# A change to a kernel

A Trainium2 kernel in Tile. Each change is traced through the code before it is run; then its result is given, and at the end why.

## The inputs

From the reference program:

~~~python
D_MODEL = 1024
BATCH = 1
SEQ = 256
DEPTH = 1
DEC_BATCH = 1
DEC_SEQ = 1024
PAST_LEN = 512
GRID_W = 64
HEAD_DIM_A = 64
WIDTH_A = D_MODEL
N_HEADS_A = WIDTH_A // (2 * HEAD_DIM_A)
HEAD_DIM_B = 64
WIDTH_B = D_MODEL
N_HEADS_B = WIDTH_B // HEAD_DIM_B
LORA_R = 64
D_MIX = WIDTH_A + WIDTH_B
D_SHIFT = 3 * WIDTH_B + 4 * LORA_R
D_IN = 4 * WIDTH_A + D_SHIFT + WIDTH_B
Q_BLOCK = 128
ROPE_BASE = 10000.0
NORM_EPS = 1e-6
SUBLN_EPS = 1e-5
LNX_EPS = 64e-5
kernel_name = 'hymba_diffattn_rwkv7_prefix_dit'
F32 = jnp.float32
_first_inputs = setup_inputs
_narrow_inputs = setup_inputs
~~~

The reference program's inputs, by name, type and shape:

~~~text
x_prompt: float32 [1, 256, 1024]
x_sample: float32 [1, 1024, 1024]
cache_k: float32 [1, 1, 512, 8, 2, 64]
cache_v: float32 [1, 1, 512, 8, 128]
state_rwkv: float32 [1, 1, 2, 16, 64, 64]
c: float32 [1, 1024]
c_ctx: float32 [1024]
norm_g: float32 [1, 1024]
w_ada: float32 [1, 1024, 3072]
b_ada: float32 [1, 3072]
w_in: float32 [1, 1024, 8448]
lam_q1: float32 [1, 64]
lam_k1: float32 [1, 64]
lam_q2: float32 [1, 64]
lam_k2: float32 [1, 64]
subln_g: float32 [1, 128]
shift_mu: float32 [1, 2, 3328]
decay_w0: float32 [1, 2, 1024]
decay_w2: float32 [1, 2, 64, 1024]
iclr_a0: float32 [1, 2, 1024]
iclr_a2: float32 [1, 2, 64, 1024]
k_k: float32 [1, 1024]
k_a: float32 [1, 1024]
r_k: float32 [1, 16, 64]
lnx_g: float32 [1, 1024]
lnx_b: float32 [1, 1024]
w_out: float32 [1, 2048, 1024]
final_g: float32 [1024]
~~~

## The kernel

This version passes the check below. Parts that the changes do not touch are left out, as marked.

~~~python
import math
from contextlib import ExitStack
import numpy as np
import concourse.bass as bass
import concourse.tile as tile
from concourse import mybir
from concourse._compat import with_exitstack
F32 = mybir.dt.float32
F32R = mybir.dt.float32r
AF = mybir.ActivationFunctionType
ALU = mybir.AluOpType
AX = mybir.AxisListType
PSUM = bass.MemoryType.PSUM
DRAM = bass.MemoryType.DRAM
P = 128
D = 1024
KD = D // P
TL = 1024
TP = 256
T = TL + TP
NT = T // P
# ... lines 22 to 24 left out
H = 8
HD = 64
HB = 16
LR = 64
CH = 32
SEG = 256
NC = SEG // CH
COL_Q, COL_K, COL_V, COL_GA = 0, D, 2 * D, 3 * D
COL_R, COL_KB, COL_VB, COL_LORA, COL_GB = 4 * D, 5 * D, 6 * D, 7 * D, 7 * D + 4 * LR
CHUNKS = ((0, 512), (512, 512), (1024, 256))
UP = T + 3
DECAY = math.exp(-0.5)
# ... lines 37 to 42 stand in the diff
    return t + 1 if t < TL else t + 2
@with_exitstack
def tile_kernel(ctx: ExitStack, tc: tile.TileContext, i: dict, o: dict, heads=H, phases=3):
    nc = tc.nc
    dram = ctx.enter_context(tc.tile_pool(name="dram", bufs=1, space=DRAM))
    kp = ctx.enter_context(tc.tile_pool(name="kp", bufs=1))
    s = {}
    def scratch(name, shape):
        s[name] = dram.tile(shape, F32, tag=name, name=name)
    scratch("qhi", [D, T])
    scratch("qlo", [D, T])
    scratch("khi", [D, NK])
# ... lines 55 to 62 stand in the diff
    scratch("n2", [HB, T])
    scratch("oT", [2 * D, T])
# ... lines 65 to 70 stand in the diff
    neglam = kp.tile([P, 1], F32, name="neglam")
    subg = kp.tile([P, 1], F32, name="subg")
    lnh = kp.tile([P, 2, 8], F32, name="lnh")
    with ExitStack() as p1:
        hp = p1.enter_context(tc.tile_pool(name="hp", bufs=1))
# ... lines 76 to 91 left out
        gs = hp.tile([P, KD, 2], F32, name="gs")
# ... lines 93 to 98 left out
        wp = p1.enter_context(tc.tile_pool(name="wp", bufs=2))
        psg = p1.enter_context(tc.tile_pool(name="psg", bufs=3, space=PSUM))
        with ExitStack() as p0:
            sp = p0.enter_context(tc.tile_pool(name="sp", bufs=1))
            xp = p0.enter_context(tc.tile_pool(name="xp", bufs=2))
            pst = p0.enter_context(tc.tile_pool(name="pst", bufs=2, space=PSUM))
# ... lines 105 to 174 left out
            ss = sp.tile([P, NT], F32, name="ss")
# ... lines 176 to 190 left out
                    pt = pst.tile([P, 512], F32, tag="pt", name=f"pt{g0}_{k}")
# ... lines 192 to 201 left out
        for dst, src, m, a in ((ka2[:, 0, :], "k_a", 0.5, 0.0), (ka2[:, 1, :], "k_a", -0.5, 1.0),
                               (lnh[:, 0, :], "lnx_g", 0.5, 0.0), (lnh[:, 1, :], "lnx_b", 0.5, 0.0)):
# ... lines 204 to 207 left out
        wcs = ap.tile([P, 8, 5, 2, NC], F32, name="wcs")
# ... lines 209 to 220 left out
            whi = wp.tile([P, KD, P], F32R, tag="whi", name=f"whi_{nm}")
            wlo = wp.tile([P, KD, P], F32R, tag="wlo", name=f"wlo_{nm}")
# ... lines 223 to 292 left out
            td = ap.tile([P, T], F32, tag="td", name=f"td{p}{d}")
# ... lines 294 to 324 left out
        def products(p, d, r, k, kn, wx, td, ta):
            st = -1 if d else 1
            for c0 in range(0, T // CH, NC):
                sg = c0 // NC
                it = 0 if sg == 4 else (4 - sg if d else 1 + sg)
                tk = slice(c0 * CH, (c0 + NC) * CH)
                v3 = lambda x: x[:, tk].rearrange("p (c t) -> p c t", t=CH)
                ra = ap.tile([P, NC, HD], F32, tag="ra", name=f"ra{p}{d}{c0}", bufs=2)
                bk = ap.tile([P, NC, HD], F32, tag="bk", name=f"bk{p}{d}{c0}", bufs=1)
                rv, av = ra[:, ::st, 0:CH], ra[:, ::st, CH:HD][:, :, ::st]
                kv, bv = bk[:, ::st, 0:CH], bk[:, ::st, CH:HD][:, :, ::st]
                wv_ = wx[:, c0:c0 + NC]
# ... lines 337 to 343 stand in the diff
                nc.gpsimd.tensor_tensor(ta[:, tk], ta[:, tk], k[:, tk], op=ALU.mult)
                nc.gpsimd.tensor_tensor(kv, v3(ta), v3(td), op=ALU.mult)
                km = ap.tile([P, NC, P], F32, tag="km", name=f"km{p}{d}{c0}", bufs=1)
# ... lines 347 to 352 left out
                pt = psm.tile([P, NC // 2, P], F32, tag="psm", name=f"ptk{p}{d}{c0}")
                for c in range(0, NC, 2):
                    nc.tensor.transpose(pt[:, c // 2, :], bk[:, c:c + 2], ident)
                for e in range(2):
# ... lines 357 to 363 stand in the diff
            yield padded(u)
            k = shift(u, COL_KB + p * P, f"k{p}")
# ... lines 366 to 394 left out
            kn = ap.tile([P, T], F32, tag="kn", name=f"kn{p}")
# ... lines 396 to 484 left out
        for n, (c0, gen, nm) in enumerate(plan):
# ... lines 486 to 493 left out
        nw = heads * 10
        for h in range(2):
            nc.sync.dma_start(s["wc"][:, 0:nw, h, :], wcs[64 * h:64 * h + 64, 0:heads].rearrange("r p i d c -> r (p i d) c"))
# ... lines 497 to 535 stand in the diff
        return SEG * (sg if d == 0 else 3 - sg)
    def rsq(x, scale, eps, nm):
        n = x.shape[1]
        r = wk.tile([P, 8], F32, tag="rsq", name=f"rsq{nm}", bufs=2)[:, 0:n]
        e = nc.gpsimd
        if scale != 1.0 or eps != 0.0:
            e.tensor_scalar(x, x, scale, eps, op0=ALU.mult, op1=ALU.add)
        e.tensor_tensor(r, x, nhalf[:, 0:n], op=ALU.pow)
        e.tensor_tensor(x, x, r, op=ALU.mult)
# ... lines 545 to 562 stand in the diff
        n = 32 * len(grp)
# ... lines 564 to 571 stand in the diff
        e = nc.gpsimd
        e.memset(tt[:n], 0.0)
        e.memset(tt.rearrange("p s t -> p (s t)")[:n, 0:CH * CH:CH + 1], 1.0)
        for t in range(CH - 1):
            j, w = t + 1, CH - 1 - t
            mv = tmp[:n, 0:j * w].rearrange("p (j w) -> p j w", w=w)
# ... lines 578 to 690 stand in the diff
                                    ident[0:64, 0:64])
            nc.scalar.copy(fo, px[0:64, 0:256].rearrange("p (d k) -> p d k", d=2))
# ... lines 693 to 737 stand in the diff
    def load_q(h, g):
        n0, n = QG[g]
        c = slice(n0, n0 + n)
# ... lines 741 to 746 left out
    def load_k(h, g):
# ... lines 748 to 753 left out
        src = s["khi"][h * P:(h + 1) * P, c].rearrange("(m r) k -> r m k", m=2)
# ... lines 755 to 758 left out
    def load_v(h, g):
        k0, n = KC[g]
        z = "s" if g == 3 else ""
        vk = ap.tile([P, n // P, P], F32, tag="vk" + z, name=f"vk_{h}_{g}", bufs=1 if g == 3 else 4)
# ... lines 763 to 795 stand in the diff
            q = qs[h, qb // 4][m].bitcast(F32R)
            rows = slice(64 * m, 64 * m + 64)
            qc = slice(qb % 4 * P, qb % 4 * P + P)
            kn = B["kn"]
            nk = len(B["ch"])
            ka, kl, _ = ks[h, B["ch"][c]]
# ... lines 802 to 806 left out
            nc.vector.tensor_scalar(pm[:, c * 512:c * 512 + kn], sc, -0.125, mn[:, c - 1:c] if c else None, op0=ALU.mult,
                                    op1=ALU.min, accum_out=mn[:, c:c + 1])
            if c < nk - 1:
# ... lines 810 to 820 stand in the diff
            nk = len(B["ch"])
            l = B["l"]
            b = qb % 4
            ns = 1 if nk == 1 else ES
# ... lines 825 to 830 left out
        def combine(n, c):
            B = st[n]
            v = slice(512 * c, 512 * c + B["kn"])
            a = B["p"][0][:, v]
            nc.vector.scalar_tensor_tensor(a, B["p"][1][:, v], B["cc"], a, op0=ALU.mult, op1=ALU.add)
        def trans(n, c):
# ... lines 837 to 859 stand in the diff
            nt = B["kn"] // P
            last = len(B["ch"]) - 1
            for t in range(nt):
                nc.tensor.matmul(po, B["aT"][c][:, t * P:(t + 1) * P], vk[:, t, :],
                                 start=(c == 0 and t == 0), stop=(c == last and t == nt - 1))
# ... lines 865 to 888 stand in the diff
            nc.gpsimd.tensor_tensor(f, f, sg, op=ALU.add)
# ... lines 890 to 905 stand in the diff
        for g in range(4):
# ... lines 907 to 911 left out
        for n in range(NB + 2):
# ... lines 913 to 916 left out
            if new:
                h, qb = blocks[n]
                nk = 1 if qb >= 8 else 3
                if qb % 4 == 0:
                    ob = ap.tile([P, 4, P], F32, tag="ob", name=f"ob{h}_{qb}", bufs=2)
                    l = ap.tile([P, 2, 4], F32, tag="l", name=f"l{h}_{qb}", bufs=2)
                    ss = ap.tile([P, 4], F32, tag="oss", name=f"oss{h}_{qb}", bufs=2)
                st[n] = {"ch": (3,) if qb >= 8 else (0, 1, 2), "kn": 256 if qb >= 8 else 512, "p": (pbuf[n % 2], pbuf[2]), "aT": [],
# ... lines 925 to 933 stand in the diff
                        load_v(h + 1, 0)
                    if qb == 5:
                        load_q(h + 1, 0)
# ... lines 937 to 959 stand in the diff
                yield cost
            for c in range(nk, kp_ - 1):
                combine(p, c + 1)
            if new and h + 1 < heads:
# ... lines 964 to 967 left out
                if qb == 9:
# ... lines 969 to 1056 stand in the diff
    nc.vector.tensor_scalar(x, x, scale, eps, op0=ALU.mult, op1=ALU.add)
    nc.scalar.activation(r, x, AF.Sqrt)
    nc.vector.reciprocal(r, r)
    nc.vector.tensor_tensor(x, x, r, op=ALU.mult)
# ... lines 1061 to 1112 stand in the diff
OUT = (("y_prompt", (1, TP, D)), ("y_sample", (1, TL, D)), ("new_k", (1, 1, TP, H, 2, HD)),
       ("new_v", (1, 1, TP, H, 2 * HD)), ("new_s", (1, 1, 2, HB, HD, HD)))
def constants():
    f = np.float32
    inv = (f(10000.0) ** (-np.arange(16, dtype=f) / f(16))).astype(f)
# ... lines 1118 to 1122 left out
        pos = (tok // HD if d < 32 else tok % HD).astype(f)
# ... lines 1124 to 1160 left out
~~~

## The check

Each version is built for the chip and then run in the instruction-level simulator with its race detector on. The run must end, and the outputs must be finite and agree with the reference within bounds. A version can fail by a data race, a semaphore race, a deadlock, NaN or inf, wrong values, a read of memory that it has not written, or a refusal by the build. The simulator fills memory that was never written with NaN and refuses most reads of bytes that still belong to an earlier tile. Tile gives a tile its slot at its first write; tiles of one tag take their slots in the order in which the code first writes them, while other ready work may be reordered; a deadlock over slots is found when the kernel is built.

## Change 1, to the kernel above

~~~diff
--- before.py
+++ after.py
@@ -37,6 +37,11 @@
 LAM_INIT = 0.2
 RATE = 1.0
 ES = 2
+TBUF = 3
+YBUF = 1
+NDEL = 6
+ODEL = 8
+PDEL = 14
 PV_A = (("norm_g", 8), ("b_ada", 24), ("shift_mu", 52), ("decay_w0", 16), ("iclr_a0", 16), ("k_k", 8))
 PV_B = (("k_a", 8), ("r_k", 8), ("lnx_g", 8), ("lnx_b", 8), ("subln_g", 1))
 def upos(t):
@@ -55,8 +60,8 @@
     scratch("klo", [D, NK])
     scratch("va", [H, T, P])
     scratch("ga", [D, T])
-    scratch("ra", [H, 5, HD, 2, 2, NC * HD])
-    scratch("kt", [H, 5, HD, 2, 2, NC * P])
+    scratch("ra", [H, 5, 2, HD, 2, 2, NC // 2 * HD])
+    scratch("kt", [H, 5, 2, HD, 2, 2, NC // 2 * P])
     scratch("vb", [T, D])
     scratch("bv", [D, T])
     scratch("gb", [D, T])
@@ -65,6 +70,7 @@
     scratch("wc", [HD, 8 * 5 * 2, 2, NC])
     scratch("gate", [2, D])
     scratch("y", [2, T, D])
+    scratch("acc", [T, D])
     gate_d = s["gate"]
     ident = kp.tile([P, P], F32, name="ident")
     nc.sync.dma_start(ident, i["ident"])
@@ -337,7 +343,8 @@
                 nc.vector.tensor_tensor(rv, v3(r), wv_[:, :, 1 - d:1 - d + CH], op=ALU.mult)
                 nc.vector.scalar_tensor_tensor(av, v3(k), pc("k_k", p), wv_[:, :, d:d + CH], op0=ALU.mult, op1=ALU.mult)
                 for h in range(2):
-                    nc.sync.dma_start(s["ra"][p, it, :, h, d], ra[64 * h:64 * h + 64].rearrange("r c x -> r (c x)"))
+                    nc.sync.dma_start(s["ra"][p, it, :, :, h, d].rearrange("f r y -> r f y"),
+                                      ra[64 * h:64 * h + 64].rearrange("r (f c) x -> r f (c x)", f=2))
                 nc.vector.scalar_tensor_tensor(bv, v3(ta), 1.0, v3(kn), op0=ALU.add, op1=ALU.mult)
                 nc.vector.scalar_tensor_tensor(bv, bv, -0.5, v3(td), op0=ALU.mult, op1=ALU.mult)
                 nc.gpsimd.tensor_scalar(ta[:, tk], ta[:, tk], ka2[:, 0, p:p + 1], ka2[:, 1, p:p + 1], op0=ALU.mult, op1=ALU.add)
@@ -357,7 +364,8 @@
                     for h in range(2):
                         nc.scalar.copy(km[64 * h:64 * h + 64, e:NC:2, 0:HD], pt[64 * e:64 * e + 64, :, 64 * h:64 * h + 64])
                 for h in range(2):
-                    nc.sync.dma_start(s["kt"][p, it, :, h, d], km[64 * h:64 * h + 64].rearrange("r c x -> r (c x)"))
+                    nc.sync.dma_start(s["kt"][p, it, :, :, h, d].rearrange("f r y -> r f y"),
+                                      km[64 * h:64 * h + 64].rearrange("r (f c) x -> r f (c x)", f=2))
         def b_k(p):
             rows = slice(p * P, (p + 1) * P)
             u = ut(f"u_k{p}")
@@ -497,39 +505,36 @@
     if phases >= 2:
         with ExitStack() as p2:
             mix_phase(p2, tc, i, o, s, ident, dram, neglam, subg, lnh, heads)
-    if phases >= 3:
-        with ExitStack() as p3:
-            out_phase(p3, tc, i, o, s)
 def mix_phase(ctx, tc, i, o, s, ident, dram, neglam, subg, lnh, heads):
     nc = tc.nc
-    cp = ctx.enter_context(tc.tile_pool(name="cp", bufs=1))
-    wk = ctx.enter_context(tc.tile_pool(name="wk", bufs=1))
-    ap = ctx.enter_context(tc.tile_pool(name="at", bufs=1))
-    pss = ctx.enter_context(tc.tile_pool(name="pss", bufs=3, space=PSUM))
+    op = ctx.enter_context(tc.tile_pool(name="op", bufs=1))
     psx = ctx.enter_context(tc.tile_pool(name="psx", bufs=1, space=PSUM))
     pst = ctx.enter_context(tc.tile_pool(name="pst2", bufs=2, space=PSUM))
-    ctx.enter_context(tc.manual_schedule())
+    cw = ctx.enter_context(ExitStack())
+    cp = cw.enter_context(tc.tile_pool(name="cp", bufs=1))
+    wk = cw.enter_context(tc.tile_pool(name="wk", bufs=1))
+    aw_ = cw.enter_context(ExitStack())
+    ap = aw_.enter_context(tc.tile_pool(name="at", bufs=1))
+    pss = aw_.enter_context(tc.tile_pool(name="pss", bufs=2, space=PSUM))
     lanes = [x for x in range(2) if x < heads]
     items = {x: [(p, g) for p in range(x, heads, 2) for g in range(-1, 4)] for x in lanes}
     n_item = len(items[0])
+    n_half = 2 * n_item
+    HN = NC // 2
     bank = [psx.tile([P, 512], F32, name=f"bank{x}") for x in range(2)]
-    ysb = {(x, n): cp.tile([P, NC, HD], F32, name=f"ys{x}{n}") for x in lanes for n in range(2)}
-    wcs = cp.tile([HD, 8, 5, 2, 2, NC], F32, name="wcs")
-    nc.sync.dma_start(wcs[:, 0:heads].rearrange("r p i d h c -> r (p i d h c)"),
-                      s["wc"][:, 0:10 * heads].rearrange("r x h c -> r (x h c)"))
+    yb = psx.tile([P, 512], F32, name="yb")
     nhalf = cp.tile([P, 8], F32, name="nhalf")
     nc.gpsimd.memset(nhalf, -0.5)
     slots = {}
-    Tbs = [cp.tile([P, 2, NC, CH], F32, name=f"Tb{n}") for n in range(2)]
     for x in lanes:
         for n in range(2):
-            L = cp.tile([P, 2, 2, NC, P], F32, name=f"L{x}{n}")
-            R = cp.tile([P, 2, NC, P], F32, name=f"R{x}{n}")
+            L = cp.tile([P, 2, 2, HN, P], F32, name=f"L{x}{n}")
+            R = cp.tile([P, HN, 2, P], F32, name=f"R{x}{n}")
             for h in range(2):
                 for d in range(2):
                     nc.vector.tensor_copy(L[0:64, h, d, :, 0:64],
-                                          ident[0:64, 0:64].unsqueeze(1).broadcast_to([HD, NC, HD]))
-            slots[x, n] = (L, R, Tbs[n])
+                                          ident[0:64, 0:64].unsqueeze(1).broadcast_to([HD, HN, HD]))
+            slots[x, n] = (L, R)
     def tok0(sg, d):
         if sg < 0:
             return TL
@@ -545,18 +550,19 @@
         e.tensor_tensor(x, x, r, op=ALU.mult)
         e.tensor_scalar(x, x, -0.5, 1.5, op0=ALU.mult, op1=ALU.add)
         e.tensor_tensor(x, x, r, op=ALU.mult)
-    def load_item(m):
+    def load_half(j):
+        m, f = j // 2, j % 2
         for x in lanes:
             p, sg = items[x][m]
-            L, R, Tb = slots[x, m % 2]
+            L, R = slots[x, j % 2]
             nc.sync.dma_start(L[64:128].rearrange("r h d c y -> r (h d c y)"),
-                              s["kt"][p, sg + 1].rearrange("r h d y -> r (h d y)"))
+                              s["kt"][p, sg + 1, f].rearrange("r h d y -> r (h d y)"))
             nc.sync.dma_start(L[0:64, :, :, :, 64:128].rearrange("r h d c y -> r (h d c) y"),
-                              s["ra"][p, sg + 1].rearrange("r h d (c y) -> r (h d c) y", y=HD))
+                              s["ra"][p, sg + 1, f].rearrange("r h d (c y) -> r (h d c) y", y=HD))
             for d in range(2):
-                t0 = tok0(sg, d)
-                src = s["vb"][t0:t0 + SEG, p * P:(p + 1) * P].rearrange("(c t) v -> t c v", t=CH)
-                nc.sync.dma_start(R[64:96, d], src[:, ::-1] if d else src)
+                t0 = tok0(sg, d) + P * (1 - f if d else f)
+                src = s["vb"][t0:t0 + P, p * P:(p + 1) * P].rearrange("(c t) v -> t c v", t=CH)
+                nc.sync.dma_start(R[64:96, :, d, :], src[:, ::-1] if d else src)
     tds = {}
     def inverse(b):
         grp = [(x, m) for x in lanes for m in (2 * b, 2 * b + 1) if m < n_item]
@@ -564,8 +570,9 @@
         aw = wk.tile([P, CH, CH], F32, tag="aw", name=f"aw{b}")
         for g, (x, m) in enumerate(grp):
             p, sg = items[x][m]
-            kt = s["kt"][p, sg + 1, CH:HD].rearrange("t h d (c y) -> (h d c) t y", y=P)
-            nc.sync.dma_start(aw[32 * g:32 * g + 32], kt[:, :, 96:128])
+            for f in range(2):
+                kt = s["kt"][p, sg + 1, f, CH:HD].rearrange("t h d (c y) -> (h d c) t y", y=P)
+                nc.sync.dma_start(aw[32 * g + 16 * f:32 * g + 16 * f + 16], kt[:, :, 96:128])
         yield
         tt = wk.tile([P, CH, CH], F32, tag="tt", name=f"tt{b}")
         tmp = wk.tile([P, CH * CH // 4], F32, tag="tmp", name=f"tmp{b}")
@@ -578,113 +585,128 @@
             e.tensor_tensor(mv, aw[:n, t:t + 1, t + 1:CH].broadcast_to([n, j, w]),
                             tt[:n, 0:j, t:t + 1].broadcast_to([n, j, w]), op=ALU.mult)
             e.tensor_tensor(tt[:n, 0:j, t + 1:CH], tt[:n, 0:j, t + 1:CH], mv, op=ALU.add)
-            if t % 2:
-                yield
-        td = dram.tile([P, CH, CH], F32, tag=f"td{b % 2}", name=f"td{b}")
+            yield
+        td = dram.tile([CH, P, CH], F32, tag=f"td{b % 2}", name=f"td{b}")
         tds[b] = (td, {(x, m): g for g, (x, m) in enumerate(grp)})
-        yield
-        nc.sync.dma_start(td[:n].rearrange("p s t -> p (s t)"), tt[:n].rearrange("p s t -> p (s t)"))
-    def load_inv(m):
+        nc.gpsimd.dma_start(td[:, 0:n].rearrange("s u t -> u s t"), tt[:n])
+    Tbs = {}
+    def load_inv(j):
+        m, f = j // 2, j % 2
         td, grp = tds[m // 2]
         for x in lanes:
-            g = grp[x, m]
-            Tb = slots[x, m % 2][2]
-            for h in range(2):
-                r, q = 32 * g + 16 * h, 64 * x + 32 * h
-                nc.sync.dma_start(Tb[q:q + 32].rearrange("s d c t -> s (d c) t"), td[r:r + 16].rearrange("c s t -> s c t"))
-    sts, fins = {}, {}
-    def load_state(x, p):
-        st = wk.tile([HD, 2, P], F32, tag="st", name=f"st{p}", bufs=2)
-        for d in range(2):
-            nc.sync.dma_start(st[:, d, :].rearrange("v (h k) -> v h k", h=2),
-                              i["state_rwkv"][0, 0, d, 2 * p:2 * p + 2].rearrange("h v k -> v h k"))
-        sts[p] = st
+            u = 32 * grp[x, m] + 16 * f
+            Tb = cp.tile([P, 16, CH], F32, tag="Tb", name=f"Tb{x}_{j}", bufs=TBUF)
+            for q in range(3):
+                nc.sync.dma_start(Tb[32 * q:32 * q + 32].rearrange("s u t -> s (u t)"),
+                                  td[:, u:u + 16].rearrange("s u t -> s (u t)"))
+            Tbs[x, j] = Tb
+    def prep(j, x):
+        L = slots[x, j % 2][0]
+        Tb = Tbs.pop((x, j))
+        Lv = L[0:96].rearrange("p h d c y -> p (h d c) y")[:, :, 96:128]
+        At = cp.tile([P, 16, CH], F32, tag="At", name=f"At{x}_{j}", bufs=2)
+        nc.vector.transpose(At[0:96], Lv)
+        pp = pst.tile([P, 512], F32, tag="pt", name=f"pp{x}_{j}")
+        for u in range(16):
+            for q in range(3):
+                r = slice(32 * q, 32 * q + 32)
+                nc.tensor.matmul(pp[r, 32 * u:32 * u + 32], At[r, u, :], Tb[r, u, :], start=True, stop=True,
+                                 tile_position=(32 * q, 32 * q))
+        nc.scalar.copy(Lv, pp[0:96].rearrange("p (u t) -> p u t", t=CH))
+    sts, fins, wcs = {}, {}, {}
+    def load_pairs(m):
+        p0 = items[0][m][0]
+        n = len(lanes)
+        w = wk.tile([HD, 2, 5, 2, 2, NC], F32, tag="wc", name=f"wc{p0}", bufs=2)
+        nc.sync.dma_start(w[:, 0:n].rearrange("r p i d h c -> r (p i d h c)"),
+                          s["wc"][:, 10 * p0:10 * (p0 + n)].rearrange("r x h c -> r (x h c)"))
+        for x in lanes:
+            p = p0 + x
+            wcs[p] = w[:, x]
+            st = wk.tile([HD, 2, P], F32, tag="st", name=f"st{p}", bufs=2)
+            for d in range(2):
+                nc.sync.dma_start(st[:, d, :].rearrange("v (h k) -> v h k", h=2),
+                                  i["state_rwkv"][0, 0, d, 2 * p:2 * p + 2].rearrange("h v k -> v h k"))
+            sts[p] = st
     def start_item(x, m):
         p, sg = items[x][m]
-        R = slots[x, m % 2][1]
+        R = slots[x, 0][1]
         if sg == -1:
-            nc.gpsimd.memset(R[0:64, :, 0, :], 0.0)
-            load_state(x, p)
+            nc.gpsimd.memset(R[0:64, 0], 0.0)
         if sg == 0:
-            ensure("pt", 2)
-            px = pst.tile([P, 512], F32, tag="pt", name=f"pst{p}")
-            recycle("pt", 2, None)
+            px = bank[x]
             for g in range(4):
                 nc.tensor.transpose(px[0:64, 64 * g:64 * g + 64], sts[p][:, g // 2, 64 * (g % 2):64 * (g % 2) + 64],
                                     ident[0:64, 0:64])
-            nc.scalar.copy(R[0:64, :, 0, :], px[0:64, 0:256].rearrange("p (d v) -> p d v", d=2))
-    def step(m, k, fill):
-        zs = {}
+            nc.scalar.copy(R[0:64, 0], px[0:64, 0:256].rearrange("p (d v) -> p d v", d=2))
+    ysb = {}
+    def step(j, k, fill):
+        m, f = j // 2, j % 2
+        c = HN * f + k
         for x in lanes:
-            L, R, Tb = slots[x, m % 2]
+            L, R = slots[x, j % 2]
             for d in range(2):
                 for h in range(2):
-                    q = 64 * x + 32 * h
-                    nc.tensor.matmul(bank[x][q:q + 32, 256 + 64 * d:320 + 64 * d], L[0:96, h, d, k, 96:128],
-                                     R[0:96, d, k, 64 * h:64 * h + 64], start=True, stop=True, tile_position=(0, q))
-            zs[x] = wk.tile([P, P], F32, tag=f"zs{x}", name=f"zs{x}_{m}_{k}", bufs=2)
-            nc.scalar.copy(zs[x][64 * x:64 * x + 64], bank[x][64 * x:64 * x + 64, 256:384])
+                    u = 64 + 32 * h
+                    nc.tensor.matmul(bank[x][u:u + 32, 64 * d:64 * d + 64], L[0:96, h, d, k, 96:128],
+                                     R[0:96, k, d, 64 * h:64 * h + 64], start=True, stop=True, tile_position=(0, u))
+            for h in range(2):
+                u = 64 + 32 * h
+                nc.scalar.copy(R[96:128, k, :, 64 * h:64 * h + 64],
+                               bank[x][u:u + 32, 0:128].rearrange("p (d v) -> p d v", d=2))
         fill(0)
         for x in lanes:
-            L, R, Tb = slots[x, m % 2]
-            for d in range(2):
-                for h in range(2):
-                    q, u = 64 * x + 32 * h, 64 + 32 * h
-                    nc.tensor.matmul(bank[x][u:u + 32, 64 * d:64 * d + 64], Tb[q:q + 32, d, k, :],
-                                     zs[x][q:q + 32, 64 * d:64 * d + 64], start=True, stop=True, tile_position=(q, u))
-            for h in range(2):
-                u = 64 + 32 * h
-                nc.scalar.copy(R[96:128, :, k, 64 * h:64 * h + 64],
-                               bank[x][u:u + 32, 0:128].rearrange("p (d v) -> p d v", d=2))
-        fill(1)
-        for x in lanes:
             p, sg = items[x][m]
-            L, R, Tb = slots[x, m % 2]
+            L, R = slots[x, j % 2]
             for h in range(2):
                 for d in range(2):
-                    c = 64 * (2 * d + h)
-                    nc.tensor.matmul(bank[x][0:64, c:c + 64], L[:, h, d, k, 0:64], R[:, d, k, 64 * h:64 * h + 64],
+                    o_ = 64 * (2 * d + h)
+                    nc.tensor.matmul(bank[x][0:64, o_:o_ + 64], L[:, h, d, k, 0:64], R[:, k, d, 64 * h:64 * h + 64],
                                      start=True, stop=True)
             dst = None
-            if k < NC - 1:
-                dst = R[0:64, :, k + 1, :]
+            if k < HN - 1:
+                dst = R[0:64, k + 1]
+            elif f == 0:
+                dst = slots[x, (j + 1) % 2][1][0:64, 0]
             elif sg == -1:
                 fins[p] = wk.tile([HD, 2, P], F32, tag="fin", name=f"fin{p}", bufs=2)
                 dst = fins[p]
             elif sg < 3:
-                dst = slots[x, (m + 1) % 2][1][0:64, :, 0, :]
+                dst = slots[x, (j + 1) % 2][1][0:64, 0]
             if dst is not None:
-                w = wcs[:, p, sg + 1, :, :, k:k + 1].broadcast_to([HD, 2, 2, HD])
+                w = wcs[p][:, sg + 1, :, :, c:c + 1].broadcast_to([HD, 2, 2, HD])
                 nc.vector.tensor_tensor(dst.rearrange("p d (h v) -> p d h v", h=2),
                                         bank[x][0:64, 0:256].rearrange("p (d h v) -> p d h v", d=2, h=2), w, op=ALU.mult)
+        fill(1)
         for x in lanes:
-            L, R, Tb = slots[x, m % 2]
-            c = 384 + 64 * (k % 2)
+            L, R = slots[x, j % 2]
+            if c == 0:
+                ysb[x, m] = cp.tile([P, NC, HD], F32, tag=f"ys{x}", name=f"ys{x}_{m}", bufs=YBUF)
+            o_ = 128 * x + 64 * (c % 2)
             for h in range(2):
                 for d in range(2):
                     q = 64 * h + 32 * d
-                    nc.tensor.matmul(bank[x][q:q + 32, c:c + 64], L[:, h, d, k, 64:96], R[:, d, k, 64 * h:64 * h + 64],
+                    nc.tensor.matmul(yb[q:q + 32, o_:o_ + 64], L[:, h, d, k, 64:96], R[:, k, d, 64 * h:64 * h + 64],
                                      start=True, stop=True, tile_position=(0, q))
-            if k % 2:
-                nc.scalar.copy(ysb[x, m % 2][:, k - 1:k + 1, :], bank[x][:, 384:512].rearrange("p (c v) -> p c v", v=HD))
-        fill(2)
+        if c % 2:
+            for x in lanes:
+                nc.scalar.copy(ysb[x, m][:, c - 1:c + 1, :], yb[:, 128 * x:128 * x + 128].rearrange("p (c v) -> p c v", v=HD))
     def store_y(m):
         for x in lanes:
             p, sg = items[x][m]
+            y = ysb.pop((x, m))
             for h in range(2):
                 for d in range(2):
                     q = 64 * h + 32 * d
                     t0 = tok0(sg, d)
                     dst = s["y"][d, t0:t0 + SEG, p * P + 64 * h:p * P + 64 * h + 64].rearrange("(c t) v -> t c v", t=CH)
-                    nc.sync.dma_start(dst[:, ::-1] if d else dst, ysb[x, m % 2][q:q + 32])
+                    nc.sync.dma_start(dst[:, ::-1] if d else dst, y[q:q + 32])
     def finals(m):
         for x in lanes:
             p, sg = items[x][m]
             if sg != -1:
                 continue
-            ensure("pt", 2)
-            px = pst.tile([P, 512], F32, tag="pt", name=f"pfin{p}")
-            recycle("pt", 2, None)
+            px = bank[x]
             fo = wk.tile([HD, 2, P], F32, tag="st", name=f"fo{p}", bufs=2)
             for g in range(4):
                 nc.tensor.transpose(px[0:64, 64 * g:64 * g + 64], fins[p][:, g // 2, 64 * (g % 2):64 * (g % 2) + 64],
@@ -693,45 +715,46 @@
             for d in range(2):
                 nc.sync.dma_start(o["new_s"][0, 0, d, 2 * p:2 * p + 2].rearrange("h v k -> v h k"),
                                   fo[:, d, :].rearrange("v (h k) -> v h k", h=2))
-    def norm(p):
+    def norm(p, g0):
         rows = slice(p * P, (p + 1) * P)
         NG, nt = 4, 256
         v3 = lambda a: a.rearrange("p t (h v) -> p (t h) v", h=2)
         bc = lambda a: a.unsqueeze(2).broadcast_to([P, NG, HD])
-        for g0 in (8, 0, 2, 4, 6):
-            nm = f"{p}_{g0}"
-            cols = slice(g0 * P, g0 * P + nt)
-            y = [wk.tile([P, 2, P], F32, tag=f"y{d}", name=f"y{d}{nm}", bufs=1) for d in range(2)]
-            for d in range(2):
-                nc.sync.dma_start(y[d], s["y"][d, cols, rows].rearrange("(t p) v -> p t v", p=P))
-            gb = wk.tile([P, nt], F32, tag="gb", name=f"gb{nm}", bufs=1)
-            bv = wk.tile([P, nt], F32, tag="bv", name=f"bv{nm}", bufs=1)
-            nc.sync.dma_start(gb, s["gb"][rows, cols])
-            nc.sync.dma_start(bv, s["bv"][rows, cols])
-            yield
-            m = wk.tile([P, NG], F32, tag="m", name=f"m{nm}", bufs=2)
-            r = wk.tile([P, NG], F32, tag="r", name=f"r{nm}", bufs=2)
-            nc.gpsimd.tensor_tensor(y[0], y[0], y[1], op=ALU.add)
-            yield
-            nc.vector.tensor_reduce(m, v3(y[0]), op=ALU.add, axis=AX.X)
-            nc.vector.tensor_scalar(m, m, 1.0 / HD, None, op0=ALU.mult)
-            nc.gpsimd.tensor_tensor(v3(y[0]), v3(y[0]), bc(m), op=ALU.subtract)
-            yield
-            nc.scalar.activation(y[1], y[0], AF.Square)
-            yield
-            nc.vector.tensor_reduce(r, v3(y[1]), op=ALU.add, axis=AX.X)
-            rsq(r, 1.0 / HD, 64e-5, f"ln{nm}")
-            nc.gpsimd.tensor_tensor(v3(y[0]), v3(y[0]), bc(r), op=ALU.mult)
-            yield
-            ensure("pt", 2)
-            px = pst.tile([P, 512], F32, tag="pt", name=f"pyt{nm}")
-            recycle("pt", 2, None)
-            for t in range(2):
-                nc.tensor.transpose(px[:, t * P:(t + 1) * P], y[0][:, t, :], ident)
-            nc.vector.scalar_tensor_tensor(bv, px[:, 0:nt], lnh[:, 0, p:p + 1], bv, op0=ALU.mult, op1=ALU.add)
-            nc.vector.scalar_tensor_tensor(bv, bv, lnh[:, 1, p:p + 1], gb, op0=ALU.add, op1=ALU.mult)
-            yield
-            nc.sync.dma_start(s["oT"][D + p * P:D + (p + 1) * P, cols], bv)
+        nm = f"{p}_{g0}"
+        cols = slice(g0 * P, g0 * P + nt)
+        y = [wk.tile([P, 2, P], F32, tag=f"y{d}", name=f"y{d}{nm}", bufs=1) for d in range(2)]
+        for d in range(2):
+            nc.sync.dma_start(y[d], s["y"][d, cols, rows].rearrange("(t p) v -> p t v", p=P))
+        gb = wk.tile([P, nt], F32, tag="gb", name=f"gb{nm}", bufs=1)
+        bv = wk.tile([P, nt], F32, tag="bv", name=f"bv{nm}", bufs=1)
+        nc.sync.dma_start(gb, s["gb"][rows, cols])
+        nc.sync.dma_start(bv, s["bv"][rows, cols])
+        yield
+        yield
+        m = wk.tile([P, NG], F32, tag="m", name=f"m{nm}", bufs=2)
+        r = wk.tile([P, NG], F32, tag="r", name=f"r{nm}", bufs=2)
+        nc.gpsimd.tensor_tensor(y[0], y[0], y[1], op=ALU.add)
+        yield
+        yield
+        nc.vector.tensor_reduce(m, v3(y[0]), op=ALU.add, axis=AX.X)
+        nc.vector.tensor_scalar(m, m, 1.0 / HD, None, op0=ALU.mult)
+        nc.gpsimd.tensor_tensor(v3(y[0]), v3(y[0]), bc(m), op=ALU.subtract)
+        yield
+        yield
+        nc.scalar.activation(y[1], y[0], AF.Square)
+        yield
+        nc.vector.tensor_reduce(r, v3(y[1]), op=ALU.add, axis=AX.X)
+        rsq(r, 1.0 / HD, 64e-5, f"ln{nm}")
+        nc.gpsimd.tensor_tensor(v3(y[0]), v3(y[0]), bc(r), op=ALU.mult)
+        for _ in range(NDEL):
+            yield
+        px = yb[:, 256:512]
+        for t in range(2):
+            nc.tensor.transpose(px[:, t * P:(t + 1) * P], y[0][:, t, :], ident)
+        nc.vector.scalar_tensor_tensor(bv, px[:, 0:nt], lnh[:, 0, p:p + 1], bv, op0=ALU.mult, op1=ALU.add)
+        nc.vector.scalar_tensor_tensor(bv, bv, lnh[:, 1, p:p + 1], gb, op0=ALU.add, op1=ALU.mult)
+        yield
+        nc.sync.dma_start(s["oT"][D + p * P:D + (p + 1) * P, cols], bv)
     QG = ((0, 512), (512, 512), (1024, 256))
     KC = ((0, 512), (512, 512), (1024, 512), (1536, 256))
     qs, ks = {}, {}
@@ -763,33 +786,9 @@
         src = i["cache_v"][0, 0, :, h] if g == 0 else s["va"][h, k0 - PAST:k0 - PAST + n]
         nc.sync.dma_start(vk, src.rearrange("(t p) d -> p t d", p=P))
         ks[h, g][2] = vk
-    queue = []
-    def later_act(f):
-        h = [f]
-        queue.append(h)
-        return h
-    def drain(k=None, upto=None):
-        while queue:
-            if upto is not None and not any(q is upto for q in queue):
-                return
-            if upto is None and k is not None:
-                if k == 0:
-                    return
-                k -= 1
-            queue.pop(0)[0]()
-    ring = {}
-    def recycle(tag, n, h):
-        r = ring.setdefault(tag, [])
-        r.append(h)
-        if len(r) > n:
-            r.pop(0)
-    def ensure(tag, n):
-        r = ring.get(tag, [])
-        if len(r) >= n and r[0] is not None:
-            drain(upto=r[0])
     def attention():
         blocks = [(h, qb) for h in range(heads) for qb in range(NT)]
-        st, grp = {}, {}
+        st = {}
         def scores(n, m, c):
             h, qb = blocks[n]
             B = st[n]
@@ -810,11 +809,9 @@
                 return
             w = kn * nk
             ns = 1 if nk == 1 else ES
-            def ex(k):
+            for k in range(ns):
                 v = pm[:, w // ns * k:w // ns * (k + 1)]
                 nc.scalar.activation(v, v, AF.Exp, bias=mn[:, c:c + 1], scale=-1.0, accum_out=B["l3"][:, m, k:k + 1])
-            for k in range(ns):
-                B["ex"] = later_act(lambda k=k: ex(k))
         def weight(n):
             h, qb = blocks[n]
             B = st[n]
@@ -837,23 +834,16 @@
             h, qb = blocks[n]
             B = st[n]
             kn = B["kn"]
-            ensure("pt", 2)
             pt = pst.tile([P, 512], F32, tag="pt", name=f"pa{h}_{qb}_{c}")
             for t in range(kn // P):
                 nc.tensor.transpose(pt[:, t * P:(t + 1) * P], B["p"][0][:, 512 * c + t * P:512 * c + (t + 1) * P], ident)
-            def cp_():
-                aT = ap.tile([P, 512], F32, tag="aT", name=f"aT{h}_{qb}_{c}", bufs=2)
-                nc.scalar.copy(aT[:, :kn], pt[:, :kn])
-                B["aT"].append(aT)
-            B["hT"] = later_act(cp_)
-            recycle("pt", 2, B["hT"])
+            aT = ap.tile([P, 512], F32, tag="aT", name=f"aT{h}_{qb}_{c}", bufs=2)
+            nc.scalar.copy(aT[:, :kn], pt[:, :kn])
+            B["aT"].append(aT)
         def values(n, c):
             h, qb = blocks[n]
             B = st[n]
-            while len(B["aT"]) <= c:
-                drain(1)
             if c == 0:
-                ensure("po", 1)
                 B["po"] = psx.tile([P, P], F32, tag="po", name=f"po{h}_{qb}")
             po = B["po"]
             vk = ks[h, B["ch"][c]][2]
@@ -865,24 +855,22 @@
             if c < last:
                 return
             b = qb % 4
-            def evac():
-                nc.scalar.activation(B["ob"][:, b, :], po, AF.Square, accum_out=B["ss"][:, b:b + 1])
-                nc.scalar.copy(B["ob"][:, b, :], po)
-                if qb in (3, 7, 9):
-                    outs.append(output(n))
-                del st[n]
-            recycle("po", 1, later_act(evac))
+            nc.scalar.activation(B["ob"][:, b, :], po, AF.Square, accum_out=B["ss"][:, b:b + 1])
+            nc.scalar.copy(B["ob"][:, b, :], po)
+            if qb in (3, 7, 9):
+                outs.append(output(n, B, qb % 4 + 1))
             if h + 1 < heads:
                 for g in {7: (1, 2), 9: (3,)}.get(qb, ()):
                     load_v(h + 1, g)
-        def output(n):
+            del st[n]
+        def output(n, B, gn):
             h, qb = blocks[n]
-            B = grp[n]
-            gn = B["gn"]
+            g0 = qb // 4 * 4
+            c = slice(g0 * P, (qb + 1) * P)
             nm = f"{h}_{qb}"
             f = ap.tile([P, 4], F32, tag="f", name=f"f{nm}")[:, 0:gn]
             ga = ap.tile([P, 512], F32, tag="ga", name=f"ga{nm}")[:, :gn * P]
-            nc.sync.dma_start(ga, s["ga"][h * P:(h + 1) * P, B["c"]])
+            nc.sync.dma_start(ga, s["ga"][h * P:(h + 1) * P, c])
             lg, sg = B["l"][:, 0, 0:gn], B["ss"][:, 0:gn]
             nc.gpsimd.tensor_tensor(f, lg, lg, op=ALU.mult)
             nc.gpsimd.tensor_scalar(f, f, 1e-5 * P, None, op0=ALU.mult)
@@ -890,16 +878,16 @@
             rsq(f, 1.0 / P, 0.0, f"o{nm}")
             ov = B["ob"][:, 0:gn, :]
             nc.gpsimd.tensor_tensor(ov, ov, f.unsqueeze(2).broadcast_to([P, gn, P]), op=ALU.mult)
-            for _ in range(4):
+            for _ in range(ODEL):
                 yield
-            ensure("pt", 2)
-            pt = pst.tile([P, 512], F32, tag="pt", name=f"pot{nm}")
-            for t in range(gn):
-                nc.tensor.transpose(pt[:, t * P:(t + 1) * P], B["ob"][:, t, :], ident)
-            nc.vector.scalar_tensor_tensor(ga, pt[:, :gn * P], subg, ga, op0=ALU.mult, op1=ALU.mult)
-            recycle("pt", 2, None)
-            yield
-            nc.sync.dma_start(s["oT"][h * P:(h + 1) * P, B["c"]], ga)
+            px = yb[:, 256:512]
+            for t0 in range(0, gn, 2):
+                for t in range(2):
+                    nc.tensor.transpose(px[:, t * P:(t + 1) * P], B["ob"][:, t0 + t, :], ident)
+                gv = ga[:, t0 * P:(t0 + 2) * P]
+                nc.vector.scalar_tensor_tensor(gv, px, subg, gv, op0=ALU.mult, op1=ALU.mult)
+                yield
+            nc.sync.dma_start(s["oT"][h * P:(h + 1) * P, c], ga)
         pbuf = [ap.tile([P, NKL], F32, name=f"pb{k}") for k in range(3)]
         for g in range(3):
             load_q(0, g)
@@ -925,9 +913,6 @@
                          "ob": ob, "l": l, "ss": ss}
                 for k, sh_ in (("mn", [P, 2, 3]), ("l3", [P, 2, ES]), ("cc", [P, 1])):
                     st[n][k] = ap.tile(sh_, F32, tag=k, name=f"{k}{h}_{qb}", bufs=3)
-                if qb in (3, 7, 9):
-                    g0 = qb // 4 * 4
-                    grp[n] = {"ob": ob, "l": l, "ss": ss, "gn": qb + 1 - g0, "c": slice(g0 * P, (qb + 1) * P)}
                 if h + 1 < heads:
                     if qb == 2:
                         load_k(h + 1, 0)
@@ -937,23 +922,18 @@
             kp_ = len(st[p]["ch"]) if p is not None else 0
             cost = 0.45 if nk == 3 else 0.25
             for c in range(nk):
-                drain(1)
                 scores(n, 0, c)
                 yield cost
             if p is not None:
-                drain(upto=st[p]["ex"])
                 weight(p)
                 combine(p, 0)
             if pp is not None:
-                drain(1)
                 values(pp, len(st[pp]["ch"]) - 1)
                 yield 0.87
             if p is not None:
-                drain(1)
                 trans(p, 0)
                 yield 0.43
             for c in range(nk):
-                drain(1)
                 if c < kp_ - 1:
                     combine(p, c + 1)
                 scores(n, 1, c)
@@ -969,88 +949,161 @@
                     load_k(h + 1, 3)
                     load_q(h + 1, 2)
             for c in range(kp_ - 1):
-                drain(1)
                 trans(p, c + 1)
                 yield 0.43
-                drain(1)
                 values(p, c)
                 yield 0.87
-        while queue:
-            drain(1)
-            yield 0.3
+    TORD = (8, 9, 2, 3, 4, 5, 0, 1, 6, 7)
+    n_set = (heads + 1) // 2
+    def project(j, fp=None):
+        sl = [h * P for h in (2 * j, 2 * j + 1) if h < heads]
+        na = len(sl)
+        sl += [D + r for r in sl]
+        KS = len(sl)
+        whi = op.tile([P, 4, D], F32R, tag="whi", name=f"wohi{j}")
+        wlo = op.tile([P, 4, D], F32R, tag="wlo", name=f"wolo{j}")
+        for k, r in enumerate(sl):
+            for n in range(2):
+                c = slice(n * 512, n * 512 + 512)
+                w = op.tile([P, 512], F32, tag="wst", name=f"wst{j}_{k}_{n}", bufs=2)
+                nc.sync.dma_start(w, i["w_out"][0, r:r + P, c])
+                yield
+                nc.scalar.copy(whi[:, k, c], w)
+                nc.gpsimd.tensor_tensor(wlo[:, k, c], w, whi[:, k, c], op=ALU.subtract)
+        last = j == n_set - 1
+        if last:
+            fp = fp()
+            gb = fp.tile([P, 2, D], F32, name="gateb")
+            fg = fp.tile([P, D], F32, name="fgb")
+            for m in range(2):
+                nc.scalar.dma_start(gb[:, m, :], s["gate"][m].unsqueeze(0).broadcast_to([P, D]))
+            nc.scalar.dma_start(fg, i["final_g"].unsqueeze(0).broadcast_to([P, D]))
+        for t in TORD:
+            cols = slice(t * P, t * P + P)
+            of = op.tile([P, 4, P], F32, tag="of", name=f"of{j}_{t}")
+            ohi = op.tile([P, 4, P], F32R, tag="ohi", name=f"ohi{j}_{t}")
+            olo = op.tile([P, 4, P], F32R, tag="olo", name=f"olo{j}_{t}")
+            for b in range(2):
+                r = D * b + sl[0]
+                nc.sync.dma_start(of[:, na * b:na * b + na], s["oT"][r:r + na * P, cols].rearrange("(k p) t -> p k t", p=P))
+            acc = op.tile([P, D], F32, tag="acc", name=f"acc{j}_{t}")
+            if j > 0:
+                nc.sync.dma_start(acc, s["acc"][cols])
+            yield
+            nc.scalar.copy(ohi[:, 0:KS], of[:, 0:KS])
+            nc.gpsimd.tensor_tensor(olo[:, 0:KS], of[:, 0:KS], ohi[:, 0:KS], op=ALU.subtract)
+            yield
+            if last:
+                x = fp.tile([P, D], F32, tag="x", name=f"x{t}", bufs=2)
+                src = i["x_sample"][0, cols, :] if t < 8 else i["x_prompt"][0, (t - 8) * P:(t - 7) * P, :]
+                nc.sync.dma_start(x, src)
+            for n in range(2):
+                c = slice(n * 512, n * 512 + 512)
+                ps = pst.tile([P, 512], F32, tag="pt", name=f"pso{j}_{t}_{n}")
+                for k in range(KS):
+                    nc.tensor.matmul(ps, ohi[:, k, :], whi[:, k, c], start=(k == 0), stop=False)
+                    nc.tensor.matmul(ps, ohi[:, k, :], wlo[:, k, c], start=False, stop=False)
+                    nc.tensor.matmul(ps, olo[:, k, :], whi[:, k, c], start=False, stop=(k == KS - 1))
+                if j == 0:
+                    nc.scalar.copy(acc[:, c], ps)
+                else:
+                    nc.vector.tensor_tensor(acc[:, c], ps, acc[:, c], op=ALU.add)
+                yield
+            if not last:
+                nc.sync.dma_start(s["acc"][cols], acc)
+                continue
+            m = 1 if t < 8 else 0
+            nc.gpsimd.tensor_tensor(acc, acc, gb[:, m, :], op=ALU.mult)
+            nc.vector.tensor_tensor(x, x, acc, op=ALU.add)
+            ss = fp.tile([P, 1], F32, tag="ss", name=f"fss{t}", bufs=2)
+            y = fp.tile([P, D], F32, tag="y", name=f"fy{t}", bufs=2)
+            nc.scalar.activation(y, x, AF.Square, accum_out=ss)
+            rsqrt(nc, fp, ss, 1.0 / D, 1e-6, f"f{t}")
+            nc.vector.scalar_tensor_tensor(y, x, ss, fg, op0=ALU.mult, op1=ALU.mult)
+            dst = o["y_sample"][0, cols, :] if t < 8 else o["y_prompt"][0, (t - 8) * P:(t - 7) * P, :]
+            nc.scalar.dma_start(dst, y)
     att = attention()
-    outs = []
-    norms = []
+    outs, norms, projs = [], [], []
     later = {}
     state = {"credit": 0.0, "inv": None}
-    def attn():
-        r = next(att, None)
-        for g in outs[:1]:
-            if next(g, "end") == "end":
-                outs.pop(0)
-        return r
+    def turn(q):
+        if q and next(q[0], "end") == "end":
+            q.pop(0)
     inv = inverse(0)
     next(inv)
-    load_item(0)
-    attn()
-    if n_item > 1:
-        load_item(1)
-    for _ in range(32):
-        next(inv, None)
-        attn()
+    load_half(0)
+    load_pairs(0)
+    next(att)
+    load_half(1)
     for _ in inv:
-        pass
+        next(att)
     load_inv(0)
-    for _ in range(8):
-        attn()
-    if n_item > 1:
-        load_inv(1)
+    load_inv(1)
+    for x in lanes:
+        prep(0, x)
     n_tick = n_item * NC
-    total = heads * (8 * (6 * 0.45 + 3 * 1.3) + 2 * (4 * 0.25 + 1.3)) - 40 * 0.5
-    rate = total / (3 * n_tick) * RATE
+    total = heads * (8 * (6 * 0.45 + 3 * 1.3) + 2 * (4 * 0.25 + 1.3)) - 32 * 0.5
+    rate = total / (2 * n_tick) * RATE
     def at(t, f):
         later.setdefault(t, []).append(f)
     def fill(pos):
         state["credit"] += rate
         while state["credit"] > 0:
-            r = attn()
+            r = next(att, None)
             if r is None:
                 break
+            turn(outs)
             state["credit"] -= r
         if state["inv"] is not None:
-            next(state["inv"], None)
-        if norms and pos != 1:
-            if next(norms[0], "end") == "end":
-                norms.pop(0)
+            for _ in range(1 + pos):
+                next(state["inv"], None)
+        turn(norms)
+        if pos:
+            turn(projs)
     for m in range(n_item):
-        for k in range(NC):
-            t = m * NC + k
+        sg = items[0][m][1]
+        for c in range(NC):
+            t = m * NC + c
+            j, k = 2 * m + c // HN, c % HN
             for f in later.pop(t, []):
                 f()
-            if k == 0:
+            if c == 0:
                 for x in lanes:
                     start_item(x, m)
-                if 1 <= m and m + 1 < n_item:
-                    load_item(m + 1)
                 if m % 2 == 0 and m + 2 < n_item:
                     state["inv"] = inverse(m // 2 + 1)
-                    at(t + 2 * NC - 2, lambda m=m: load_inv(m + 2))
-                    if m + 3 < n_item:
-                        at(t + 2 * NC + 1, lambda m=m: load_inv(m + 3))
-            step(m, k, fill)
+                if sg == 2 and m + 2 < n_item:
+                    load_pairs(m + 2)
+            if k == 0 and 1 <= j and j + 1 < n_half:
+                at(t + 1, lambda j=j: load_half(j + 1))
+                if j + 1 >= 2:
+                    at(t + 1, lambda j=j: load_inv(j + 1))
+            if k == 2 and j + 1 < n_half:
+                for x in lanes:
+                    prep(j + 1, x)
+            step(j, k, fill)
         at(t + 2, lambda m=m: store_y(m))
         at(t + 2, lambda m=m: finals(m))
-        if m % 5 == 4:
-            for x in lanes:
-                at(t + 4, lambda q=items[x][m][0]: norms.append(norm(q)))
+        for sg_, gs in ((-1, (8,)), (2, (2, 4)), (3, (0, 6))):
+            if sg == sg_:
+                for g0 in gs:
+                    for x in lanes:
+                        at(t + 5, lambda q=items[x][m][0], g0=g0: norms.append(norm(q, g0)))
+        if sg == 3 and m + 1 < n_item:
+            at(t + PDEL, lambda j=m // 5: projs.append(project(j)))
     for t in sorted(later):
         for f in later[t]:
             f()
-    while attn() is not None:
+    while next(att, None) is not None:
+        turn(outs)
+    while outs or norms or projs:
+        turn(outs)
+        turn(norms)
+        turn(projs)
+    aw_.close()
+    cw.close()
+    for _ in project(n_set - 1, lambda: ctx.enter_context(tc.tile_pool(name="fp", bufs=1))):
         pass
-    for g in outs + norms:
-        for _ in g:
-            pass
 def rsqrt(nc, pool, x, scale, eps, nm):
     shape = list(x.shape)
     r = pool.tile(shape, F32, tag="rsq_r", name=f"rsq_r{nm}")
@@ -1061,52 +1114,6 @@
     nc.vector.tensor_tensor(x, x, r, op=ALU.mult)
     nc.vector.tensor_scalar(x, x, -0.5, 1.5, op0=ALU.mult, op1=ALU.add)
     nc.vector.tensor_tensor(x, x, r, op=ALU.mult)
-def out_phase(ctx, tc, i, o, s):
-    nc = tc.nc
-    wq = ctx.enter_context(tc.tile_pool(name="wq", bufs=1))
-    oq = ctx.enter_context(tc.tile_pool(name="oq", bufs=2))
-    pso = ctx.enter_context(tc.tile_pool(name="pso2", bufs=8, space=PSUM))
-    KO = 2 * KD
-    whi = wq.tile([P, KO, D], F32R, name="wohi")
-    wlo = wq.tile([P, KO, D], F32R, name="wolo")
-    gb = wq.tile([P, 2, D], F32, name="gateb")
-    fg = wq.tile([P, D], F32, name="fgb")
-    for m in range(2):
-        nc.scalar.dma_start(gb[:, m, :], s["gate"][m].unsqueeze(0).broadcast_to([P, D]))
-    nc.scalar.dma_start(fg, i["final_g"].unsqueeze(0).broadcast_to([P, D]))
-    for k in range(KO):
-        w = oq.tile([P, D], F32, tag="wo", name=f"wo{k}", bufs=1)
-        nc.sync.dma_start(w, i["w_out"][0, k * P:(k + 1) * P, :])
-        nc.scalar.copy(whi[:, k, :], w)
-        nc.gpsimd.tensor_tensor(wlo[:, k, :], w, whi[:, k, :], op=ALU.subtract)
-    for t in range(NT):
-        of = oq.tile([P, KO, P], F32, tag="of", name=f"of{t}")
-        olo = oq.tile([P, KO, P], F32R, tag="olo", name=f"olo{t}", bufs=1)
-        nc.sync.dma_start(of, s["oT"][:, t * P:(t + 1) * P].rearrange("(k p) t -> p k t", p=P))
-        ohi = oq.tile([P, KO, P], F32R, tag="ohi", name=f"ohi{t}")
-        nc.scalar.copy(ohi, of)
-        nc.vector.tensor_tensor(olo, of, ohi, op=ALU.subtract)
-        x = oq.tile([P, D], F32, tag="x", name=f"x{t}")
-        src = i["x_sample"][0, t * P:(t + 1) * P, :] if t < 8 else i["x_prompt"][0, (t - 8) * P:(t - 7) * P, :]
-        nc.sync.dma_start(x, src)
-        m = 1 if t < 8 else 0
-        for n in range(2):
-            c = slice(n * 512, n * 512 + 512)
-            ps = pso.tile([P, 512], F32, tag="ps", name=f"pso{t}_{n}")
-            for k in range(KO):
-                nc.tensor.matmul(ps, ohi[:, k, :], whi[:, k, c], start=(k == 0), stop=False)
-                nc.tensor.matmul(ps, ohi[:, k, :], wlo[:, k, c], start=False, stop=False)
-                nc.tensor.matmul(ps, olo[:, k, :], whi[:, k, c], start=False, stop=(k == KO - 1))
-            g = oq.tile([P, 512], F32, tag="g", name=f"g{t}_{n}", bufs=1)
-            nc.vector.tensor_tensor(g, ps, gb[:, m, c], op=ALU.mult)
-            nc.gpsimd.tensor_tensor(x[:, c], x[:, c], g, op=ALU.add)
-        ss = oq.tile([P, 1], F32, tag="ss", name=f"fss{t}")
-        y = oq.tile([P, D], F32, tag="y", name=f"fy{t}")
-        nc.scalar.activation(y, x, AF.Square, accum_out=ss)
-        rsqrt(nc, oq, ss, 1.0 / D, 1e-6, f"f{t}")
-        nc.vector.scalar_tensor_tensor(y, x, ss, fg, op0=ALU.mult, op1=ALU.mult)
-        dst = o["y_sample"][0, t * P:(t + 1) * P, :] if t < 8 else o["y_prompt"][0, (t - 8) * P:(t - 7) * P, :]
-        nc.scalar.dma_start(dst, y)
 IN = ("x_prompt", "x_sample", "cache_k", "cache_v", "state_rwkv", "c", "c_ctx", "norm_g", "w_ada", "b_ada",
       "w_in", "lam_q1", "lam_k1", "lam_q2", "lam_k2", "subln_g", "shift_mu", "decay_w0", "decay_w2",
       "iclr_a0", "iclr_a2", "k_k", "k_a", "r_k", "lnx_g", "lnx_b", "w_out", "final_g")
~~~

### Trace

1. The diff, hunk by hunk.
   - Constants `TBUF`, `YBUF`, `NDEL`, `ODEL` and `PDEL` are new.
   - Scratch `ra` and `kt` gain a half axis of 2. DRAM scratch `acc` is new.
   - `products` writes the two halves.
   - `out_phase` goes and `project` replaces it. `manual_schedule` goes.
   - PSUM is now `bank0`, `bank1`, `yb`, `po`, two `pt` and two `pss`.
   - `L`, `R` are half-size. `Tb`, `At` become tagged tiles, and `prep` folds the inverse into `L`.
   - `load_half`, `load_inv` and `load_pairs` replace the item loads.
   - `step` has two fills instead of three.
   - `norm` handles one `g0` per generator, with more yields.
   - The attention queue (`later_act`, `drain`, `ensure`, `recycle`) goes.
   - The driver gets `turn` and the list `projs`.

2. Space in PSUM: 2 + 1 + 1 + 2 + 2 = 8 banks of 2 KiB, exactly the 8 that exist. Nothing is left over, and nothing more is asked for. An SBUF total cannot be formed, since the sizes of several `at` tiles are in left-out lines.

3. Layout of the halves. The `ra` tile's 8 chunks split as `(f c)`, 4 per half, already in scan order through `::st`. For d=1, `load_half` takes tokens at `t0 = tok0 + P * (1 - f)` with `src[:, ::-1]`, so f=0 takes the last 128 tokens reversed. For d=0 it is `P * f`. These agree with the chunk order, and both sides of `R[64:96, :, d, :]` are [32, 4, 128].

4. Does `prep` compute the former pair of products? `Lv` is [96, 16, 32], with u = h·8 + d·4 + c. `At` holds each 32×32 block transposed, so the matmul gives `Lv_block @ Tb`. Then (L·T)ᵀR = Tᵀ(LᵀR), the former result. `aw` rows 32g+16f carry the same (h d c) order. The three row tiles write `pp[r]` in quadrants 0, 1 and 2 of one bank, one quadrant each. The Trainium skill says colliding row tiles were measured raising the error in one bank × quadrant; that does not occur here.

5. `Tb` with three slots: `load_inv(0)` and `load_inv(1)` want four tiles before any `prep`. The fourth, `Tb1_1`, waits for `prep(0, 0)`, which needs `Tb0_0` and `load_half(0)`, both issued earlier. No cycle appears in these lines.

6. `ys` with `YBUF = 1`: the next item's first write is the copy at c=1, tick 8(m+1)+1. `store_y(m)` is run at the top of that same tick (`at(t + 2)`), before `step`. The order holds.

7. Is the inverse issued before `load_inv` looks it up? It gets `1 + pos` turns per fill, 3 per tick, and needs 33 (1 + 31 + the end): 11 ticks from 8m, so ticks 8m to 8m+10. The first use is at 8m+13. `tds[b]` exists by then.

8. `yb[:, 256:512]` is shared by `norm` and `output`. Each issues its transposes and readers with no yield between, so neither overwrites the other unread. State transposes through `bank[x]` run between steps, when all of its data has been taken. `start=True` on the chunk matmuls clears bits, not data, as the skill states.

9. `project(j)` reads `s["oT"][r:r + na * P, cols]`, with r = D + sl[0] for b=1. Those rows are written only by the last line of `norm`. Is every `norm` of pairs 0 and 1 issued before project 0 reads its columns? Only the driver's order ensures it; a dependency can be drawn only to a write already traced.

10. Cost of one `norm`: yields 2 + 2 + 2 + 1 + NDEL 6 + 1 = 14, so the store to `oT` comes at the 15th `next`. `turn(norms)` serves only `norms[0]`, once per fill, and `step` calls `fill(0)` and `fill(1)`: turns 2T and 2T+1 at tick T. A set of five items has 10 norms = 150 turns, against 40 ticks × 2 = 80.

11. First set by hand.
    - m=0 ends at t=7; two norms (g0=8) come at tick 12, and are done by tick 26.
    - m=3 ends at t=31; four norms (g0=2, 4) come at tick 36: turns 72–131.
    - m=4 ends at t=39; four norms (g0=0, 6) come at tick 44, behind them: g0=0 at 132–146 and 147–161, g0=6 at 162–176 and 177–191.
    - So the store for pair 1, g0=6 is at turn 191, tick 95.

12. `project(0)` is appended at 39 + PDEL = tick 53, and gets one `next` per tick (`if pos:`). Eight weight yields take ticks 53–60. Tile index i of `TORD` loads `of` at tick 61 + 4i, as each tile has four yields.
    - t=8 (i=0): tick 61, norms done.
    - t=2 (i=2): tick 69, g0=2 done by turn 101.
    - t=0 (i=6): tick 85, after turn 161 (tick 80).
    - t=6 (i=8): tick 93, turn 187; but pair 1's g0=6 is stored at turn 191.
    The load of rows D+128..D+255, columns 768..895 is issued before their only write.

13. Middle trip, to see whether the margin recovers. Set 1's norms follow from turn 192: g0=8 ends at 221, and g0=2 at 236 and 251. `project(0)` ends at tick 101; `project(1)` starts at 102 and loads t=8 at 110, t=2 at 118 (turn 237). The second g0=2 norm ends at 251. The gap has widened: t=6 loads at tick 142 (turn 285), while its norms end at 326 and 341. Only the last project, run after `while outs or norms or projs`, sees everything.

14. Does something else order them? `oT` is a DRAM tile with bufs=1 and no earlier contents. The later `norm` store becomes a write after the read, so Tile makes it wait for the load rather than the reverse. There is no race, but the load takes never-written bytes, NaN in the simulator.

15. Weighing: the early read is fixed by program order on every schedule, and is met inside the mix phase. No build fault or race is shown by the printed lines. The removed `manual_schedule` leaves order to Tile's tracking, and no cycle was found. The forecast is a read of `oT` bytes never written, which are NaN in the simulator.

Verdict before the run: it reads memory that it has not written, or goes out of bounds (chance of passing: 8 in 100).

### Result

The version produced NaN or inf.

~~~text
NonfiniteError: oT_72 has 16384 nan elements, 50%
~~~

## Trying a fix

Steps 10 to 12 found it. One `of` load of `oT` covers 256 by 128 = 32768 elements; the message's 16384, 50%, is one pair's unwritten 128 by 128 block, at `t=6`. `turn(norms)` must supply 150 turns per 40 ticks; a second call gives 160.

~~~diff
--- before.py
+++ after.py
@@ -1059,4 +1059,5 @@
                 next(state["inv"], None)
         turn(norms)
+        turn(norms)
         if pos:
             turn(projs)
~~~

With four turns per tick, set 0's norms end at turn 263, tick 65; `project(0)` first needs `g0=0` at tick 85. Set 1's end at tick 105, before its first load at 110, and set 2's at 145, before `project(2)` starts. The backlog no longer grows. Buffers and space are unchanged, and norms still run singly. The remaining risk is a wrong value or a race that the NaN stop hid. Chance of passing: 85 in 100.

The patched version passed the check.

The run confirms that the NaN is gone and shows no second fault that the check can see; the patched version was not run on a chip. The patch cures the fault by count: 150 turns fit in 160. It gives up half the spacing in ticks that `NDEL` sets, and order still rests on the driver. A wait in `project` before its `of` load, until both norms have stored, would not depend on `PDEL` or `NDEL`.

## Why change 1 failed

The code decides this case. Tile can order a load only behind a store already traced, so a generator that reads a DRAM tile must be advanced to its load after every generator whose write of those bytes the load needs has been advanced to its store. Before the change `out_phase` was called after `mix_phase` had run every norm to its end, which protected the load of `oT`.

A chip would be harmed too (not run): the load is traced first, and takes whatever the DRAM holds.

The trace in hindsight. Steps 10 to 12 decided it, and their counts hold. Step 14 correctly carried the early read to NaN in the simulator. The result settles the doubt of step 9: nothing beyond driver order held the load back. Step 13's later early reads in `project(1)` follow from the code but were not shown by the failing run; in the patched version the doubled turns put those stores ahead of their loads as well. Step 2 left the SBUF total open because lines were left out; the run got past the build.

To carry over. When a change interleaves a consumer generator with producer generators through a DRAM scratch tile, count the turns to each producer's store and each consumer's load. Tile can order a load only behind stores already traced, so look for a guard, or for turn counts that put each store first.
